# A change to a kernel

A Trainium2 kernel in raw Bass. Each change is traced through the code before it is run; then its result is given, and at the end why.

## The inputs

From the reference program:

~~~python
D_MODEL = 1024
BATCH = 1
SEQ = 512
DEPTH = 2
GRID_W = 64
CHUNK = 128
EPS = 1e-6
MIX_WIDTH = D_MODEL
RET_HEADS = 8
RET_DH = (MIX_WIDTH // 2) // RET_HEADS
RET_WIDTH = RET_HEADS * RET_DH
ROPE_BASE = 10000.0
NA_HEADS = 8
NA_DH = (MIX_WIDTH // 2) // NA_HEADS
NA_WIDTH = NA_HEADS * NA_DH
NA_WIN_R = 8
NA_WIN_C = 16
NA_QBLK = 16
AB_IN_DIM = 4 * RET_WIDTH + 3 * NA_WIDTH
SSD_INNER = 2 * D_MODEL
SSD_HEADDIM = 64
SSD_HEADS = SSD_INNER // SSD_HEADDIM
SSD_GROUPS = 4
SSD_HPG = SSD_HEADS // SSD_GROUPS
SSD_STATE = 128
SSD_CONV = 5
SSD_XBC = SSD_INNER + 2 * SSD_GROUPS * SSD_STATE
SSD_IN_DIM = SSD_INNER + SSD_XBC + 2 * SSD_HEADS
FFN_DIM = 2816
FFN_CONV = 3
N_EVEN = (DEPTH + 1) // 2
N_ODD = DEPTH // 2
CHUNK_2 = 64
N_MIXERS = 4
N_A = len(range(0, DEPTH, N_MIXERS))
N_B = len(range(1, DEPTH, N_MIXERS))
N_C = len(range(2, DEPTH, N_MIXERS))
N_D = len(range(3, DEPTH, N_MIXERS))
Q_BLOCK = 128
MLA_HEADS = 16
MLA_NOPE = 64
MLA_ROPE = 32
MLA_V = 64
def setup_inputs(seed=0):
    out = dict(first_inputs(seed))
    for name, value in second_inputs(seed + 1).items():
        if name != "x":
            out[name + "_2"] = value
    return out
def setup_inputs(seed=0):
    import zlib
    import numpy as np
    out = dict(_drawn_inputs(seed))
    spreads = {}
    factors = {'c_conv_b': 2.952,
     'norm_mix_2': 6.07,
     'norm_ffn_2': 3.682,
     'mla_q_norm_2': 8.0,
     'mla_kv_norm_2': 8.0,
     'mla_q_gain_2': 8.0,
     'mla_k_gain_2': 8.0,
     'mlstm_head_norm_2': 8.0}
    for name, (base, spread) in spreads.items():
        noise = np.random.default_rng([zlib.crc32(name.encode()), seed]).standard_normal(out[name].shape)
        drawn = base * np.exp(spread * noise) if base else spread * noise
        out[name] = __import__('jax').numpy.asarray(drawn.astype(out[name].dtype))
    for name, factor in factors.items():
        out[name] = (out[name] * factor).astype(out[name].dtype)
    return out
~~~

## The kernel

This version passes the check below. Parts that the changes do not touch are left out, as marked.

~~~python
import math
from contextlib import ExitStack
import numpy as np
import concourse.bass as bass
from concourse import mybir
F32 = mybir.dt.float32
F32R = mybir.dt.float32r
ALU = mybir.AluOpType
ACT = mybir.ActivationFunctionType
AX = mybir.AxisListType
P = 128
SEQ = 512
DM = 1024
KT = DM // P
NT = SEQ // P
EPS = 1e-6
HD = 64
# ... lines 18 to 55 left out
TABLES = {"base": [("ident", P), ("ones", P)],
# ... lines 57 to 61 left out
def shape_tables():
# ... lines 63 to 73 left out
    def angles(half, base_row, rows):
        inv = (f(1.0) / (f(10000.0) ** (np.arange(half, dtype=f) / f(half)))).astype(f)
        ang = np.arange(SEQ, dtype=f)[:, None] * inv[None, :]
        cos, sin = np.cos(ang).T.astype(f), np.sin(ang).T.astype(f)
# ... lines 78 to 81 left out
    cos, sin = angles(32, 0, P)
# ... lines 83 to 99 left out
class At:
    def __init__(self, base, r=None, step=4):
        self.base, self.r, self.step = base, r, step
    def __add__(self, k):
        return At(self.base + k, self.r, self.step)
    def half(self):
        return At(self.base // 2, self.r, self.step // 2)
    def quarter(self):
        return At(self.base // 4, self.r, self.step // 4)
    def value(self, mult=1, plus=0):
        b = self.base * mult + plus
        return b if self.r is None else self.r * (self.step * mult) + b
def tiles(eng, lo, hi, group=4):
# ... lines 113 to 120 left out
def build(nc, A, stop=None):
    with ExitStack() as ctx:
        sems = {}
        def sem(name):
            if name not in sems:
                sems[name] = ctx.enter_context(nc.semaphore(name))
            return sems[name]
# ... lines 128 to 144 left out
        mT, m_at = place("mT", KT * SEQ)
        rstd, _ = place("rstd", SEQ)
        sq, _ = place("sq", 2 * SEQ)
# ... lines 148 to 156 left out
        bank = [ctx.enter_context(nc.psum_tensor(f"bank{i}", [P, SEQ], F32)) for i in range(8)]
        def tile(m, lo=0, hi=P):
            if isinstance(m, At):
                if m.r is None:
                    m = m.base
                else:
                    return arena[lo:hi, bass.ds(m.value(SEQ), SEQ)]
            return arena[lo:hi, m * SEQ:(m + 1) * SEQ]
# ... lines 165 to 183 left out
        AB_T = table_map("ab", 28 * SEQ)
# ... lines 185 to 189 left out
        def const(v, lo=0, hi=P):
# ... lines 191 to 199 left out
        act_order, dve_order = ordered("act_order"), ordered("dve_order")
# ... lines 201 to 268 left out
        def act_rsqrt(act, src, dst, scale, eps, done, lo=0, hi=P):
# ... lines 270 to 288 left out
        def act_square(act, m):
            act.activation(mt(m), xt(m), ACT.Square).then_inc(sem("norm_sq"), 1)
# ... lines 291 to 407 left out
        def act_high(act, name, k):
            src, ready, _ = MIXERS[name]
            ready(act, k)
            if k.base >= 2:
                act.wait_ge(sem("w_used"), k.value(1, FIRST[name] - 1))
            c = (k.base % 2) * SEQ
            act.activation(ahi[:, c:c + SEQ], src(k), ACT.Copy).then_inc(sem("a_hi"), 1)
        def dve_low_part(dve, name, k):
            dve.wait_ge(sem("a_hi"), k.value(1, A0[name] + 1))
            c = (k.base % 2) * SEQ
            dve.tensor_tensor(alo[:, c:c + SEQ], MIXERS[name][0](k), ahi[:, c:c + SEQ], ALU.subtract).then_inc(sem("a_lo"), 1)
# ... lines 419 to 440 left out
        def pe_down(pe, name, K, d, free):
            b0 = FIRST[name]
            order = BANKS_FREED.get(name, (4, 5, 6, 7, 0, 1, 2, 3))
            def part(k, m):
                return pe_product(pe, name, k, m)
            if name in FIRST_ROWS:
                pe_down_first(pe, name)
            last = K - 1 if d < 4 else K - 2
            for lo, hi in ((2, last),) if name in FIRST_ROWS else ((0, 1), (1, last)):
                for k in tiles(pe, lo, hi):
                    pe.wait_ge(sem("a_lo"), k.value(1, A0[name] + 1))
                    pe.wait_ge(sem("w_lo"), k.value(1, b0 + 1))
                    for m in order if lo == 0 else range(KT):
                        if lo == 0:
                            free(pe, m)
                        mm = part(k, m)
                    mm.then_inc(sem("w_used"), 1)
            skew = K - 1 - last
            for s in range(KT + 2 * skew):
# ... lines 460 to 463 left out
                if skew and s < KT:
                    mm = part(At(K - 2), s)
                    if s == KT - 1:
                        mm.then_inc(sem("w_used"), 1)
                if s >= 2 * skew:
                    m = s - 2 * skew
                    part(At(K - 1), m).then_inc(sem("down_done" if m < KT - 1 else "w_used"), 1)
            if d < 4:
                pe_post(pe, d)
        def pe_down_first(pe, name):
            for k, lo, hi in FIRST_ROWS[name]:
# ... lines 475 to 478 left out
                pe_row(pe, name, k, lo, hi)
        def pe_row(pe, name, k, lo, hi):
            if lo == 0:
                pe.wait_ge(sem("a_lo"), A0[name] + k + 1)
                pe.wait_ge(sem("w_lo"), FIRST[name] + k + 1)
            for m in BANKS_FREED[name][lo:hi]:
                if k == 0:
                    MIXERS[name][2](pe, m)
                mm = pe_product(pe, name, At(k), m)
            if hi == KT:
                mm.then_inc(sem("w_used"), 1)
# ... lines 490 to 500 left out
        def act_post(act, name, K, d):
            act_split(act, At(FIRST[name] + K + 1))
            for m in range(KT):
                wait_down(act, name, K, d, m)
                act.activation(post_sq(m), bank[m][:, :], ACT.Square).then_inc(sem("post_sq"), 1)
# ... lines 506 to 519 left out
        def dve_post(dve, name, K, d, g, g0):
# ... lines 521 to 524 left out
            for m in range(1, KT - 1):
                dve.wait_ge(sem("post_sq"), 8 * d + m + 1)
                ins = dve.tensor_tensor(post_sq(0), post_sq(0), post_sq(m), ALU.add)
                if m < KT - 2:
                    dve_order(dve, ins)
# ... lines 530 to 534 left out
            for m in range(KT + 2):
                if m == 0:
                    dve.tensor_tensor(mt(0), mt(0), rstd[:, :], ALU.mult).then_inc(sem("post_unit"), 1)
                    dve.wait_ge(sem("post_unit"), 8 * d + 1)
                    dve.tensor_tensor(xt(0), xt(0), mt(0), ALU.add).then_inc(sem("x_ready"), 1)
# ... lines 540 to 547 left out
        def pool_post(pool, d):
            for m in range(1, KT):
                pool.wait_ge(sem("post_unit"), 8 * d + m + 1)
                pool.tensor_tensor(xt(m), xt(m), mt(m), ALU.add).then_inc(sem("x_ready"), 1)
        def dve_add(dve, name, K, d):
            for m in range(KT + 1):
                if m < KT:
                    wait_down(dve, name, K, d, m)
                    dve.tensor_tensor(xt(m), xt(m), bank[m][:, :], ALU.add).then_inc(sem("x_ready"), 1)
# ... lines 557 to 560 left out
        D_OF = {"ab_out": (0, 8), "down0": (1, 22), "c_out": (2, 16), "down1": (3, 22),
                "mla_o": (4, 8), "mlp_down0": (5, 32), "ml_out": (6, 8), "mlp_down1": (7, 32)}
# ... lines 563 to 567 left out
        def cbuf(m):
            c = (m.base % 4) * SEQ
            return mT[:, c:c + SEQ]
        def ubuf(m):
            c = (4 + m.base % 4) * SEQ
            return mT[:, c:c + SEQ]
        def act_ffn_up(act, f):
            b0 = FIRST[f"up{f}"]
            for lo, hi in ((0, 4), (4, 40), (40, 44)):
                for m in tiles(act, lo, hi):
# ... lines 578 to 581 left out
                    if lo == 40 and m.base >= 42:
                        act_high(act, f"down{f}", At(m.base - 42))
# ... lines 584 to 591 left out
        def dve_ffn_up(dve, f):
            b0 = FIRST[f"up{f}"]
            for lo, hi in ((0, 4), (4, 40), (40, 44)):
                for m in tiles(dve, lo, hi):
# ... lines 596 to 599 left out
                    if lo == 40 and m.base >= 42:
                        dve_low_part(dve, f"down{f}", At(m.base - 42))
# ... lines 602 to 606 left out
                    dve.scalar_tensor_tensor(out=c[:, 1:SEQ], in0=u[:, 0:SEQ - 1], scalar=col("fw", m + 132 * f),
                                             in1=c[:, 1:SEQ], op0=ALU.mult, op1=ALU.add).then_inc(sem("ffn_left"), 1)
                    dve.wait_ge(sem("ffn_left"), m.value(1, 44 * f + 1))
                    dve.scalar_tensor_tensor(out=c[:, 0:SEQ - 1], in0=u[:, 1:SEQ], scalar=col("fw", m + (132 * f + 88)),
                                             in1=c[:, 0:SEQ - 1], op0=ALU.mult, op1=ALU.add).then_inc(sem("ffn_conv"), 1)
# ... lines 612 to 618 left out
        def act_mlp_up(act, f):
            b0 = FIRST[f"mlp_up{f}"]
            for lo, hi in ((0, 4), (4, MLP_TILES - 4), (MLP_TILES - 4, MLP_TILES)):
                for m in tiles(act, lo, hi):
# ... lines 623 to 626 left out
                    if lo == MLP_TILES - 4 and m.base >= MLP_TILES - 2:
                        act_high(act, f"mlp_down{f}", At(m.base - MLP_TILES + 2))
                    act.wait_ge(sem("mlp_relu"), m.value(1, 32 * f + 1))
                    act.activation(tile(m), tile(m), ACT.Square).then_inc(sem("mlp_hidden"), 1)
        def dve_mlp_up(dve, f):
            b0 = FIRST[f"mlp_up{f}"]
            for lo, hi in ((0, 4), (4, MLP_TILES - 4), (MLP_TILES - 4, MLP_TILES)):
                for m in tiles(dve, lo, hi):
# ... lines 635 to 638 left out
                    if lo == MLP_TILES - 4 and m.base >= MLP_TILES - 2:
                        dve_low_part(dve, f"mlp_down{f}", At(m.base - MLP_TILES + 2))
# ... lines 641 to 647 left out
        def dve_softplus(dve, k, y, t, stages=(0, 1, 2, 3)):
# ... lines 649 to 652 left out
            if 1 in stages:
                dve.wait_ge(sem("sp_exp"), k + 1)
                dve.tensor_scalar(w, u, 1.0, None, ALU.add).then_inc(sem("sp_w"), 1)
                dve.wait_ge(sem("sp_w"), 2 * k + 1)
                dve_order(dve, dve.tensor_scalar(c, w, 1.0, None, ALU.subtract))
                dve.tensor_tensor(c, u, c, ALU.subtract).then_inc(sem("sp_w"), 1)
            if 2 in stages:
                dve.wait_ge(sem("sp_w"), 2 * k + 2)
                dve.wait_ge(sem("sp_ln"), 2 * k + 2)
                dve_order(dve, dve.tensor_tensor(c, c, r, ALU.mult))
            if 3 in stages:
                dve_order(dve, dve.tensor_tensor(l, l, c, ALU.add))
                dve.scalar_tensor_tensor(out=y, in0=y, scalar=0.0, in1=l, op0=ALU.max, op1=ALU.add)\
# ... lines 666 to 677 left out
        def pe_scores(pe, n0, items, n, before):
            before(pe, n)
            if n:
                pe.wait_ge(sem("item_max"), n0 + n)
            it = items[n]
            for e in range(2):
                pe.matmul(bank[e][:, 0:it["w"]], it["q"][e], it["k"][e], start=True, stop=True)\
                    .then_inc(sem("item_scored"), 1)
# ... lines 686 to 688 left out
        def pe_softmax(pe, n0, items, soft, turned, turn_banks, first, before, hook, begun, part=None):
            N = len(items)
            lo, hi = part or (0, N + 3)
            def turn(n):
                w = items[n]["w"]
                first(pe, n)
                if n >= 2:
                    pe.wait_ge(sem("item_turned"), n0 + n - 1)
                for e in range(2):
                    pe.wait_ge(sem("item_normed"), 2 * (n0 + n) + e + 1)
                    out, at = turn_at(turn_banks, n, e, w)
                    for c in range(0, w, P):
                        mm = pe.transpose(out[:, at + c:at + c + P], soft(n, e)[:, c:c + P], ident)
                mm.then_inc(sem("item_transposed"), 1)
            def values(n):
                it = items[n]
                w = it["w"]
                pe.wait_ge(sem("item_turned"), n0 + n + 1)
                it["free"](pe)
                for c in range(w // P):
                    for e in range(2):
                        a = e * w + c * P
                        mm = pe.matmul(it["out"][e], it["v"][e][c], turned(n)[:, a:a + P], start=c == 0, stop=c == w // P - 1)
                mm.then_inc(sem("item_valued"), 1)
            for n in range(lo, hi):
                if begun <= n < N:
                    pe_scores(pe, n0, items, n, before)
                if n >= 3:
                    values(n - 3)
                if 0 <= n - 2 < N:
                    turn(n - 2)
                hook(pe, n)
        def act_softmax(act, n0, items, soft, turned, turn_banks, collect, hook, part=None):
            N = len(items)
            lo, hi = part or (0, N + 3)
            for n in range(lo, hi):
                if n >= 3:
                    collect(act, n - 3)
                if 0 <= n - 2 < N:
                    m = n - 2
                    w = items[m]["w"]
                    act.wait_ge(sem("item_transposed"), n0 + m + 1)
                    if m >= 2:
                        act.wait_ge(sem("item_valued"), n0 + m - 1)
                    if 2 * w <= SEQ:
                        ins = act.activation(turned(m)[:, 0:2 * w], bank[turn_banks(m)[0]][:, 0:2 * w], ACT.Copy)
                    else:
                        for e in range(2):
                            ins = act.activation(turned(m)[:, e * w:e * w + w], bank[turn_banks(m)[e]][:, 0:w], ACT.Copy)
                    ins.then_inc(sem("item_turned"), 1)
                if n < N:
                    w = items[n]["w"]
                    act.wait_ge(sem("item_max"), n0 + n + 1)
                    for e in range(2):
                        act.activation(soft(n, e)[:, 0:w], soft(n, e)[:, 0:w], ACT.Exp, bias=stat(0, n, e),
                                       scale=items[n]["scale"][e], accum_out=stat(1, n, e)).then_inc(sem("item_exp"), 1)
                hook(act, n)
        def dve_softmax(dve, n0, items, soft, ready, hook, part=None):
            N = len(items)
            lo, hi = part or (0, N + 1)
            for n in range(lo, hi):
                if n < N:
                    it = items[n]
                    w = it["w"]
                    ready(dve, n)
                    if n >= 3:
                        dve.wait_ge(sem("item_transposed"), n0 + n - 2)
                    for e in range(2):
                        dve.wait_ge(sem("item_scored"), 2 * (n0 + n) + e + 1)
                        dve_order(dve, dve.tensor_tensor_reduce(out=soft(n, e)[:, 0:w], in0=bank[e][:, 0:w], in1=it["bias"][e],
                                                                scale=1.0, scalar=NEG, op0=ALU.add, op1=ALU.max,
                                                                accum_out=stat(2, n, e)))
                    if it["minus"] is None:
                        dve.tensor_scalar(stat(0, n, 0, 2), stat(2, n, 0, 2), -1.0, None, ALU.mult).then_inc(sem("item_max"), 1)
                    else:
                        dve.tensor_tensor(stat(0, n, 0, 2), stat(2, n, 0, 2), it["minus"], ALU.mult).then_inc(sem("item_max"), 1)
                if n >= 1:
                    m = n - 1
                    w = items[m]["w"]
                    dve.wait_ge(sem("item_exp"), 2 * (n0 + m) + 2)
                    dve_order(dve, dve.reciprocal(stat(3, m, 0, 2), stat(1, m, 0, 2)))
                    for e in range(2):
                        dve.tensor_scalar(soft(m, e)[:, 0:w], soft(m, e)[:, 0:w], stat(3, m, e), None, ALU.mult)\
                            .then_inc(sem("item_normed"), 1)
                hook(dve, n)
# ... lines 774 to 776 left out
        RV, RG, NQ, NK, NV = 8, 12, 16, 20, 24
# ... lines 778 to 781 left out
        ab = {n: arena[:, a:a + w] for (n, w), a in zip(TABLES["ab"], [AB_T[n] for n, _ in TABLES["ab"]])}
        AB_FREE = NA_BIAS + NA_HEADS * RPB_READ
        def ret_table(h):
            w = WIDE - 1
            if h // 2 % 2 == 0:
                return mT[:, 2304 + h % 2 * w:2304 + (h % 2 + 1) * w]
            return over_hn[:, 3072 + 7 * SEQ:3072 + 7 * SEQ + w] if h % 2 == 0 else arena[:, AB_FREE:AB_FREE + w]
        def ret_arg(h):
            return mT[:, 2048 + h % 2 * P:2048 + (h % 2 + 1) * P]
        def ret_probs(s, e):
            a = (s % 2 * 2 + e) * SEQ
            return mT[:, a:a + SEQ]
# ... lines 794 to 800 stand in the diff
        def na_turn_banks(n):
            return (2 + n % 2,)
        def na_table(h, v):
            a = (h // 2 % 2 * 2 + h % 2) * 768 + v * 256
            return over_hn[:, a:a + 256]
        def act_ab_up(act):
            for lo, hi in ((0, 4), (4, 12), (12, 16), (16, 20), (20, 28)):
                for m in tiles(act, lo, hi):
# ... lines 809 to 814 left out
                    if lo == 12:
                        act.wait_ge(sem("ab_read"), m.value(1, 1))
# ... lines 817 to 825 left out
        def dve_ab_up(dve):
            for lo, hi in ((0, 4), (4, 16), (16, 20), (20, 28)):
                for m in tiles(dve, lo, hi) if lo < 20 else map(At, range(lo, hi)):
# ... lines 829 to 832 left out
                    if lo < 16:
                        dve_scaled(dve, "ab_in", m, 0, tile(m), "ab_read")
                    else:
                        dve_scaled(dve, "ab_in", m, 0, tile(m).rearrange("p (c r) -> p r c", r=ROWS), "ab_read",
                                   HD ** -0.5 if lo == 16 else None, "p (r c) -> p r c")
                    if lo == 0 and m.base == 3:
                        dve_ret_decays(dve)
                    if lo == 16 and m.base in (17, 18):
                        dve_ret_arg(dve, m.base - 17)
                    if lo == 20:
                        dve_rotary(dve, m.base - 20)
        def pe_turn_value(pe, i):
            if i == 0:
                pe.wait_ge(sem("ab_read"), 12)
            if i == 4:
                pe.wait_ge(sem("ab_read"), 28)
            if i >= 2:
                pe.wait_ge(sem("v_turned"), i - 1)
            at = i * P if i < 4 else SHIFT[i - 4]
            for j in range(4):
                mm = pe.transpose(bank[6 + i % 2][:, j * P:(j + 1) * P],
                                  tile((RV if i < 4 else NV) + j)[:, at:at + P], ident)
            mm.then_inc(sem("v_banked"), 1)
        def act_turn_values(act, lo, hi):
            for i in range(lo, hi):
# ... lines 858 to 869 stand in the diff
                dve.wait_ge(sem("ab_read"), 8)
            t = mT[:, (2 + n % 2) * SEQ:(3 + n % 2) * SEQ]
            dve.wait_ge(sem("rot_turned"), n + 1)
# ... lines 873 to 892 stand in the diff
                pe.wait_ge(sem("ret_probs"), 2 * s + 2)
                if s == 0:
                    pe.wait_ge(sem("v_turned"), 4)
                if t == 0 and j >= 2:
                    pe.wait_ge(sem("ret_out"), j - 1)
                for e in range(2):
                    lo, hi = rows(e)
                    c = t * SEQ + (2 * j + e) * HD
                    mm = pe.matmul(bank[2 + j % 2][lo:hi, :], vs_ret[:, c:c + HD], ret_probs(s, e), start=t == 0, stop=t == 3)
                mm.then_inc(sem("ret_valued"), 1)
# ... lines 903 to 914 stand in the diff
            dve_order(dve, dve.tensor_scalar(lg, lg, -1.0, None, ALU.mult))
            dve_softplus(dve, 0, lg, [over_a[:, i * 16:(i + 1) * 16] for i in range(5)])
            dve.tensor_scalar(stats[:, 20:28], lg[:, 0:8], -1.0, None, ALU.mult).then_inc(sem("ret_arg"), 1)
        def dve_ret_arg(dve, h):
# ... lines 919 to 922 left out
            mid = ab["dist"][:, 384:512]
            dve_order(dve, dve.tensor_scalar(ret_arg(h), mid, col("lgam", 8 + h), -1.0, ALU.mult, ALU.mult))
            dve.scalar_tensor_tensor(out=ret_arg(h), in0=mid, scalar=col("lgam", h), in1=ret_arg(h),
                                     op0=ALU.mult, op1=ALU.max).then_inc(sem("ret_arg"), 1)
        def act_ret_table(act, h):
            t, dist = ret_table(h), ab["dist"]
            if h == 2:
                act.wait_ge(sem("w_used"), FIRST["ab_in"] + 28)
            if h >= 4:
                act.wait_ge(sem("ret_probs"), 8 * (h // 2 - 1))
# ... lines 933 to 936 left out
        def dve_retention(dve):
            for s in range(16):
                j, t = divmod(s, 4)
                for e in range(2):
                    h = 2 * j + e
                    dve.wait_ge(sem("ret_table"), h + 1)
# ... lines 943 to 953 stand in the diff
                    act_ret_table(act, 2 * j + 2)
# ... lines 955 to 964 stand in the diff
                    pe.wait_ge(sem("ret_out"), j + 1)
                    pe.wait_ge(sem("ret_probs"), 32)
                    pe.matmul(bank[4][:, :], ab["blk64"], tile(RV + j), start=True, stop=True).then_inc(sem("gn_mean"), 1)
                if s == 3:
                    pe.wait_ge(sem("gn_sq"), j + 1)
                    pe.matmul(bank[5][:, :], ab["blk64"], sq[:, 0:SEQ], start=True, stop=True).then_inc(sem("gn_var"), 1)
        def gn_dve(dve, n):
            for j, s in gn_steps(n):
                y = tile(RV + j)
                if s == 1:
                    dve.wait_ge(sem("gn_mean"), j + 1)
                    dve.tensor_tensor(y, y, bank[4][:, :], ALU.subtract).then_inc(sem("gn_centered"), 1)
                if s == 5:
                    dve.wait_ge(sem("gn_rstd"), j + 1)
                    dve.wait_ge(sem("ret_gate"), j + 1)
                    dve_order(dve, dve.tensor_tensor(y, y, rstd[:, :], ALU.mult))
                    dve.scalar_tensor_tensor(out=y, in0=y, scalar=col("gn_g", j), in1=tile(RG + j), op0=ALU.mult,
# ... lines 982 to 992 stand in the diff
                        act.wait_ge(sem("gn_done"), j)
                    act_rsqrt(act, bank[5][:, :], rstd[:, :], 1.0, EPS, "gn_rstd")
        def na_free(n):
            j, b = divmod(n, 4)
# ... lines 997 to 1002 stand in the diff
        def na_item(n):
            j, b = divmod(n, 4)
            chunks = [SHIFT.index(KEY0[b]), SHIFT.index(KEY0[b] + P)]
            return {"w": 256, "q": [tile(NQ + j, *rows(e))[:, b * P:(b + 1) * P] for e in range(2)],
                    "k": [tile(NK + j, *rows(e))[:, KEY0[b]:KEY0[b] + 256] for e in range(2)],
                    "bias": [na_table(2 * j + e, (0, 1, 1, 2)[b]) for e in range(2)], "scale": [1.0] * 2, "minus": None,
                    "v": [[vs_na[:, i * SEQ + (2 * j + e) * HD:i * SEQ + (2 * j + e + 1) * HD] for i in chunks] for e in range(2)],
                    "out": [bank[6 + j % 2][rows(e)[0]:rows(e)[1], b * P:(b + 1) * P] for e in range(2)], "free": na_free(n)}
# ... lines 1011 to 1017 stand in the diff
        def na_collect(act, n):
            if n % 4 == 3:
                j = n // 4
                act.wait_ge(sem("item_valued"), n + 1)
                act.activation(tile(NV + j).rearrange("p (r c) -> p c r", r=ROWS),
                               bank[6 + j % 2][:, :].rearrange("p (c r) -> p c r", r=ROWS), ACT.Copy)\
                    .then_inc(sem("na_out"), 1)
        def pool_na_tables(pool):
# ... lines 1026 to 1033 stand in the diff
                    pool.tensor_tensor(wide(na_table(h, v), [8, SPAN], [1, ROWS]),
# ... lines 1035 to 1040 stand in the diff
                    pe_turn_value(pe, m - 16)
                if m >= 20:
# ... lines 1043 to 1069 stand in the diff
            else:
                eng.wait_ge(sem("na_out"), k.base - 3)
        def ab_src(k):
# ... lines 1073 to 1079 stand in the diff
                pe.wait_ge(sem("item_turned"), 16)
            if m >= 6:
                pe.wait_ge(sem("na_out"), m - 3)
        XC, BM, CM = 16, 32, 36
        SSD_FREE = SSD_T["stepF"]
# ... lines 1085 to 1100 left out
        def ssd_raised(h, n=1):
            if h < 2:
                return arena[:, (14 + h) * SEQ:(14 + h + n) * SEQ]
            return mT[:, (h % 4) * SEQ:(h % 4 + n) * SEQ]
        def ssd_back(h):
            if h < 2:
                return tile(10 + h)
            return mT[:, (4 + h % 2) * SEQ:(5 + h % 2) * SEQ]
# ... lines 1109 to 1119 left out
        def ssd_squares(j):
            return sq[:, SEQ:2 * SEQ] if j % 4 == 1 else sq[:, 0:SEQ]
# ... lines 1122 to 1125 left out
        def pe_c_up(pe):
            def between(pe, m):
                pe_dt(pe, {6: 0, 8: 1, 12: 2}.get(m))
# ... lines 1129 to 1164 left out
        def dve_c_up(dve):
            def taps(m, between=None):
                c, u = cbuf(m), ubuf(m)
                dve.wait_ge(sem("c_center"), m.value())
                for i, (tap, s) in enumerate(((1, -1), (0, -2), (3, 1), (4, 2))):
# ... lines 1170 to 1172 left out
                    dve.scalar_tensor_tensor(out=o, in0=a, scalar=col("cw", m + (24 * tap - 1)), in1=o, op0=ALU.mult,
                                             op1=ALU.add).then_inc(sem("c_conv" if i == 3 else "c_tap"), 1)
# ... lines 1175 to 1204 left out
        def dve_dt(dve, m):
            if m == 0:
                dve.wait_ge(sem("c_read"), 1)
                dve_order(dve, dve.tensor_scalar(ssd_dt, ssd_dt, col("dtb", 0, 0, 64), None, ALU.add))
# ... lines 1209 to 1261 left out
        def pool_decays(pool):
            pool.wait_ge(sem("cs_row"), 2)
            pool.dma_start(A["cs"], ssd_cs).then_inc(sem("rows_stored"), 16)
            def raised(h):
# ... lines 1266 to 1270 left out
                for d, out in enumerate((ssd_raised(h), ssd_back(h))):
                    ins = pool.tensor_tensor(out.rearrange("p (t j) -> p t j", t=NT),
                                             ssd_row(h, d).rearrange("p (t j) -> p t j", t=NT),
                                             wide(ssd_bias(h, 0, d), [64, NT], [0, P]), ALU.add)
# ... lines 1275 to 1283 left out
            def added(j):
# ... lines 1285 to 1287 left out
                if j % 4:
                    pool.tensor_tensor(ssd_squares(1), ssd_squares(1), ssd_squares(0), ALU.add).then_inc(sem("ssd_added"), 1)
# ... lines 1290 to 1323 left out
        def pe_ssd(pe):
            def value(q):
# ... lines 1326 to 1331 left out
                for e in range(2):
                    c = ((2 * j + e) % 8) * HD
                    mm = pe.matmul(bank[6 + j % 2][e * HD:e * HD + HD, :], ssd_x(t)[:, c:c + HD],
# ... lines 1335 to 1375 left out
        def act_ssd(act):
            def square(j):
# ... lines 1378 to 1382 left out
                act.activation(ssd_squares(j), tile(XC + j), ACT.Square).then_inc(sem("ssd_sq"), 1)
# ... lines 1384 to 1418 left out
            act_high(act, "c_out", At(0))
            act_high(act, "c_out", At(1))
# ... lines 1421 to 1430 left out
        def dve_ssd(dve):
            def skip(j):
                y = tile(XC + j)
                dve.wait_ge(sem("ssd_valued"), 4 * (j + 1))
                dve.scalar_tensor_tensor(out=y, in0=y, scalar=col("dskip", j), in1=bank[6 + j % 2][:, :], op0=ALU.mult,
                                         op1=ALU.add).then_inc(sem("ssd_y"), 1)
# ... lines 1437 to 1484 left out
        def krope(lo=0, hi=P):
# ... lines 1486 to 1528 left out
        def act_latent_squares(act, i):
            a, b, _, _ = RMS[i]
            for m in range(a, b):
# ... lines 1532 to 1534 left out
                act.activation(latent_sq(m), tile(32 + m), ACT.Square).then_inc(sem("mla_sq"), 1)
# ... lines 1536 to 1563 left out
        def dve_rope_key(dve, stage):
# ... lines 1565 to 1569 left out
            else:
# ... lines 1571 to 1574 left out
                dve.tensor_tensor(krope(), krope(), mla_sin(), ALU.add).then_inc(sem("krope"), 1)
# ... lines 1576 to 1685 left out
        def act_mla_proj(act):
            def square_pair(s, src):
                if s >= 3:
                    act.wait_ge(sem("head_sum"), s - 2)
                act.activation(pair_squares(s), src[:, :], ACT.Square).then_inc(sem("pair_read"), 1)
            def read(i):
# ... lines 1692 to 1694 left out
                if kind == "rope":
                    act.activation(q_rope(j), src[:, :], ACT.Copy, scale=col("qgr")).then_inc(sem("rope_read"), 1)
                    for x, mask in enumerate(("even32", "odd32")):
                        if j >= 2:
                            act.wait_ge(sem("pair_sq"), 2 * (j - 2) + x + 1)
                        act.activation(rope_squares(j, x), src[:, :], ACT.Square, scale=col(mask)).then_inc(sem("rope_read"), 1)
# ... lines 1701 to 1740 left out
        def pool_mla(pool):
            for s in range(16):
# ... lines 1743 to 1748 left out
                pool.tensor_tensor(pair_squares(s), pair_squares(s), other, ALU.add).then_inc(sem("pair_sq"), 1)
# ... lines 1750 to 1815 left out
        def mla_collect(act, n):
            if n % 4 == 3:
                j = n // 4
                act.wait_ge(sem("item_valued"), len(NA_ITEMS) + n + 1)
                act.activation(over_hn[:, j * SEQ:(j + 1) * SEQ], bank[4 + j % 2][:, :], ACT.Copy).then_inc(sem("mla_out"), 1)
        def nothing(eng, n=None):
            pass
        def pe_mla_soft(pe, part):
# ... lines 1824 to 1838 left out
            def hook(pe, n):
                for k, lo, hi in {32: ((0, 0, 2),), 33: ((0, 2, 3), (1, 0, 1)), 34: ((1, 1, 3),)}.get(n, ()):
                    pe_row(pe, "mla_o", k, lo, hi)
            pe_softmax(pe, len(NA_ITEMS), MLA_ITEMS, mla_soft, mla_turned, mla_turn_banks, first, before, hook, 0, part)
        def act_mla_soft(act, part):
            def hook(act, n):
                if 8 <= n < 12:
                    act_split_quarter(act, FIRST["mla_o"] + 1, n - 8)
                if n in (30, 31):
                    act_high(act, "mla_o", At(n - 30))
            act_softmax(act, len(NA_ITEMS), MLA_ITEMS, mla_soft, mla_turned, mla_turn_banks, mla_collect, hook, part)
        def dve_mla_soft(dve, part):
            def hook(dve, n):
                if 12 <= n < 16:
                    dve_split_quarter(dve, FIRST["mla_o"] + 1, n - 12)
                if n in (30, 31):
                    dve_low_part(dve, "mla_o", At(n - 30))
            def ready(dve, n):
                if n == 0:
                    dve.wait_ge(sem("q_scaled"), 2)
            dve_softmax(dve, len(NA_ITEMS), MLA_ITEMS, mla_soft, ready, hook, part)
# ... lines 1860 to 1872 left out
        def mla_banks(pe, m):
            n0 = len(NA_ITEMS)
# ... lines 1875 to 1885 left out
        vs_ml = mT
# ... lines 1887 to 1902 left out
        def ml_gate_start(n):
            return {0: 0, 3: 1, 6: 2, 8: 3, 10: 4, 12: 5, 14: 6}.get(n)
        def ml_gate_end(n):
            return {2: 0, 4: 1, 7: 2, 9: 3, 11: 4, 13: 5, 15: 6}.get(n)
# ... lines 1907 to 1925 left out
        def pe_ml_up(pe):
            def between(pe, m):
                pe_ml_gates(pe, {5: 0, 6: 1, 8: 2}.get(m))
# ... lines 1929 to 1943 left out
        def dve_ml_gates(dve, m):
            if m == 1:
                dve.wait_ge(sem("ml_c"), 1)
                dve_order(dve, dve.tensor_scalar(ml_g, ml_g, GATE_CAP, None, ALU.mult))
                dve_order(dve, dve.tensor_scalar(ml_f, ml_g, -1.0, None, ALU.mult))
            if m <= 4:
                dve_softplus(dve, 2, ml_f, ml_tmp, (m - 1,))
        def dve_ml_weights(dve):
# ... lines 1952 to 1954 left out
            dve.tensor_tensor(w_s.rearrange("p (t g) -> p t g", t=NT), cv, gv, ALU.add).then_inc(sem("ml_w"), 1)
# ... lines 1956 to 1995 left out
        def pool_ml(pool):
# ... lines 1997 to 2002 left out
            for h in range(ML_HEADS):
                pool.wait_ge(sem("ml_sq"), 2 * h + 2)
                pool.tensor_tensor(sq[:, 0:SEQ], sq[:, 0:SEQ], sq[:, SEQ:2 * SEQ], ALU.add).then_inc(sem("ml_added"), 1)
        def ml_bank(h, i):
            return bank[2 + 3 * (h % 2) + i]
        def pe_ml_total(pe, h):
            pe.wait_ge(sem("ml_added"), h + 1)
            pe.matmul(ml_bank(h, 2)[:, :], ones, sq[:, 0:SEQ], start=True, stop=True).then_inc(sem("ml_sum"), 1)
# ... lines 2011 to 2054 left out
        def act_ml(act):
# ... lines 2056 to 2064 left out
            def squares(h):
                for i in range(2):
                    act.wait_ge(sem("ml_h"), 2 * h + i + 1)
                    if h:
                        act.wait_ge(sem("ml_sum"), h)
                    act.activation(sq[:, i * SEQ:(i + 1) * SEQ], tile(8 + 2 * h + i), ACT.Square).then_inc(sem("ml_sq"), 1)
# ... lines 2071 to 2082 left out
            for n in range(16):
# ... lines 2084 to 2097 left out
                if n >= 6 and t == 2:
                    squares(h - 1)
# ... lines 2100 to 2103 left out
            act_high(act, "ml_out", At(0))
            act_high(act, "ml_out", At(1))
# ... lines 2106 to 2108 left out
            squares(3)
# ... lines 2110 to 2112 left out
        def dve_ml_gate(dve, h):
            dve.wait_ge(sem("ml_rstd"), h + 1)
            for i in range(2):
                y = tile(8 + 2 * h + i)
                dve_order(dve, dve.scalar_tensor_tensor(out=y, in0=y, scalar=col("hnorm", 2 * h + i), in1=ml_r(h),
# ... lines 2118 to 2120 left out
        def dve_ml(dve):
# ... lines 2122 to 2128 left out
            def clamp(n):
# ... lines 2130 to 2132 left out
                dve.tensor_scalar(ml_clamped(n), bc_ml[:, h * SEQ + t * P:h * SEQ + (t + 1) * P],
                                  w_s[:, t * 4 + h:t * 4 + h + 1], CAP, ALU.add, ALU.min).then_inc(sem("ml_clamped"), 1)
# ... lines 2135 to 2142 left out
            for n in range(16):
# ... lines 2144 to 2165 left out
                if n == 14:
                    dve_ml_gate(dve, 1)
                    dve_low_part(dve, "ml_out", At(0))
# ... lines 2169 to 2171 left out
            dve_low_part(dve, "ml_out", At(1))
# ... lines 2173 to 2190 left out
        def hidden(kind, base):
            def ready(eng, k):
                eng.wait_ge(sem(kind), k.value(1, base + 1))
            return ready
        def hidden_banks(kind, total):
            def free(pe, m):
                if m < 4:
                    pe.wait_ge(sem(kind), total - 3 + m)
# ... lines 2199 to 2211 stand in the diff
            return 2
        def act_out(act, name):
            d, K = D_OF[name]
            act_down(act, name, K, begun(name))
            if d < 4:
# ... lines 2217 to 2247 left out
        def _(pool):
# ... lines 2249 to 2251 left out
            pool.dma_start(arena[:, AB_T["blk64"]:AB_T["blk64"] + TABLE_WORDS["ab"]], A["t_ab"])\
# ... lines 2253 to 2272 left out
        def _(act):
# ... lines 2274 to 2278 left out
            act_ab(act)
            act_out(act, "ab_out")
# ... lines 2281 to 2291 left out
            act_out(act, "mla_o")
# ... lines 2293 to 2300 left out
        def _(dve):
# ... lines 2302 to 2305 left out
            dve_ab(dve)
            dve_out(dve, "ab_out")
# ... lines 2308 to 2316 left out
            dve_out(dve, "mla_o")
# ... lines 2318 to 2326 left out
        def _(pe):
            pe_ab_up(pe)
            pe_ab(pe)
            pe_out(pe, "ab_out")
# ... lines 2331 to 2339 left out
            pe_out(pe, "mla_o")
# ... lines 2341 to 2347 left out
def lay_out(inp):
# ... lines 2349 to 2371 left out
    ukv = a("mla_w_ukv_2")[0].reshape(KV_RANK, MLA_HEADS // 2, 2, 2, HD).transpose(0, 1, 3, 2, 4)
# ... lines 2373 to 2398 left out
    parts = {"mix_pre": by_feature(a("norm_mix_pre")), "mix_post": by_feature(a("norm_mix_post")),
# ... lines 2400 to 2403 left out
             "dskip": by_feature(np.repeat(a("c_d_skip")[0], HD)), "cnorm": by_feature(a("c_norm_g")),
# ... lines 2405 to 2432 left out
~~~

## The check

Each version is built for the chip and then run in the instruction-level simulator with its race detector on. The run must end, and the outputs must be finite and agree with the reference within bounds. A version can fail by a data race, a semaphore race, a deadlock, NaN or inf, wrong values, a read of memory that it has not written, or a refusal by the build. The simulator fills memory that was never written with NaN and refuses most reads of bytes that still belong to an earlier tile.

## Change 1, to the kernel above

~~~diff
--- before.py
+++ after.py
@@ -794,7 +794,7 @@
         def ret_minus(h):
             return stats[:, 20 + h:21 + h]
         def na_soft(n, e):
-            a = (0, 512, 2560)[n % 3] + e * 256
+            a = (2560, 0, 512)[n % 3] + e * 256
             return mT[:, a:a + 256]
         def na_turned(n):
             return mT[:, 3072 + n % 2 * SEQ:3072 + (n % 2 + 1) * SEQ]
@@ -858,12 +858,13 @@
                 act.wait_ge(sem("v_banked"), i + 1)
                 dst = vs_ret[:, i * SEQ:(i + 1) * SEQ] if i < 4 else vs_na[:, (i - 4) * SEQ:(i - 3) * SEQ]
                 act.activation(dst, bank[6 + i % 2][:, :], ACT.Copy).then_inc(sem("v_turned"), 1)
+        ROTARY = (0, 4, 1, 5, 2, 6, 3, 7)
         def pe_rotary(pe, n):
             if n == 0:
                 pe.wait_ge(sem("tables_loaded"), 16)
             else:
                 pe.wait_ge(sem("rot_done"), n)
-            pe.matmul(bank[4 + n % 2][:, :], ab["rot"], tile(n), start=True, stop=True).then_inc(sem("rot_turned"), 1)
+            pe.matmul(bank[4 + n % 2][:, :], ab["rot"], tile(ROTARY[n]), start=True, stop=True).then_inc(sem("rot_turned"), 1)
         def dve_rotary(dve, n):
             if n == 0:
                 dve.wait_ge(sem("tables_loaded"), 16)
@@ -873,20 +874,25 @@
             if n >= 2:
                 dve.wait_ge(sem("rot_done"), n - 1)
             dve.tensor_tensor(t, bank[4 + n % 2][:, :], ab["sin"], ALU.mult).then_inc(sem("rot_sin"), 1)
-            dve_order(dve, dve.tensor_tensor(tile(n), tile(n), ab["cos"], ALU.mult))
+            x = tile(ROTARY[n])
+            dve_order(dve, dve.tensor_tensor(x, x, ab["cos"], ALU.mult))
             dve.wait_ge(sem("rot_sin"), n + 1)
-            dve.tensor_tensor(tile(n), tile(n), t, ALU.add).then_inc(sem("rot_done"), 1)
+            dve.tensor_tensor(x, x, t, ALU.add).then_inc(sem("rot_done"), 1)
         def rows(h):
             return (h % 2) * HD, (h % 2) * HD + HD
+        def ret_bank(s, e):
+            return bank[(6 if s == 14 else 4 * (s % 2)) + e]
         def pe_retention(pe):
             def scores(s):
                 j, t = divmod(s, 4)
-                pe.wait_ge(sem("rot_done"), 8 if s else 5)
+                pe.wait_ge(sem("rot_done"), 2 * j + 2)
+                if s == 14:
+                    pe.wait_ge(sem("v_turned"), 11)
                 if s >= 2:
                     pe.wait_ge(sem("ret_probs"), 2 * s - 2)
                 for e in range(2):
                     lo, hi = rows(e)
-                    pe.matmul(bank[4 * (s % 2) + e][:, :], tile(4 + j, lo, hi)[:, t * P:(t + 1) * P], tile(j, lo, hi),
+                    pe.matmul(ret_bank(s, e)[:, :], tile(4 + j, lo, hi)[:, t * P:(t + 1) * P], tile(j, lo, hi),
                               start=True, stop=True).then_inc(sem("ret_scored"), 1)
             def value(s):
                 j, t = divmod(s, 4)
@@ -903,12 +909,12 @@
             for s in range(17):
                 if s < 16:
                     scores(s)
-                else:
-                    pe_scores(pe, 0, NA_ITEMS, 0, na_before)
                 if 1 <= s <= 7:
                     pe_turn_value(pe, s + 3)
                 if s >= 1:
                     value(s - 1)
+                if s in (14, 15):
+                    pe_na(pe, (s - 14, s - 13))
         def dve_ret_decays(dve):
             lg = cols[:, COL["lgam"]:COL["lgam"] + 16]
             dve.wait_ge(sem("cols_loaded"), 16)
@@ -943,11 +949,13 @@
                     dve.wait_ge(sem("ret_scored"), 2 * s + e + 1)
                     if s >= 2:
                         dve.wait_ge(sem("ret_valued"), s - 1)
-                    dve.scalar_tensor_tensor(out=ret_probs(s, e), in0=bank[4 * (s % 2) + e][:, :], scalar=HD ** -0.5,
+                    dve.scalar_tensor_tensor(out=ret_probs(s, e), in0=ret_bank(s, e)[:, :], scalar=HD ** -0.5,
                                              in1=ret_table(h)[:, 384 - t * P:896 - t * P], op0=ALU.mult, op1=ALU.mult)\
                         .then_inc(sem("ret_probs"), 1)
                 if t < 2 and j < 3:
                     dve_ret_arg(dve, 2 * j + 2 + t)
+                if s >= 14:
+                    dve_na(dve, (s - 14, s - 13))
         def act_retention(act):
             for j in range(4):
                 if j < 3:
@@ -955,10 +963,12 @@
                     act_ret_table(act, 2 * j + 3)
                 if j == 0:
                     act_turn_values(act, 4, 11)
+                if j == 3:
+                    act_na(act, (0, 2))
                 act.wait_ge(sem("ret_valued"), 4 * (j + 1))
                 act.activation(tile(RV + j), bank[2 + j % 2][:, :], ACT.Copy).then_inc(sem("ret_out"), 1)
         def gn_steps(n):
-            return [(j, n - 3 * j) for j in range(4) if 0 <= n - 3 * j < 6]
+            return [(j, n - 3 * j - 2) for j in range(4) if 0 <= n - 3 * j - 2 < 6]
         def gn_pe(pe, n):
             for j, s in gn_steps(n):
                 if s == 0:
@@ -982,11 +992,6 @@
                                              op1=ALU.mult).then_inc(sem("gn_done"), 1)
         def gn_act(act, n):
             for j, s in gn_steps(n):
-                if s == 2:
-                    act.wait_ge(sem("gn_centered"), j + 1)
-                    if j:
-                        act.wait_ge(sem("gn_var"), j)
-                    act.activation(sq[:, 0:SEQ], tile(RV + j), ACT.Square).then_inc(sem("gn_sq"), 1)
                 if s == 4:
                     act.wait_ge(sem("gn_var"), j + 1)
                     if j:
@@ -997,6 +1002,7 @@
             def free(pe):
                 if n == 0:
                     pe.wait_ge(sem("v_turned"), 11)
+                    pe.wait_ge(sem("ret_probs"), 30)
                 if b == 0 and j >= 2:
                     pe.wait_ge(sem("na_out"), j - 1)
             return free
@@ -1011,7 +1017,7 @@
         NA_ITEMS = [na_item(n) for n in range(16)]
         def na_before(pe, n):
             if n == 0:
-                pe.wait_ge(sem("ret_probs"), 30)
+                pe.wait_ge(sem("ret_probs"), 26)
         def na_first(pe, n):
             if n < 2:
                 pe.wait_ge(sem("ret_out"), 3 + n)
@@ -1026,8 +1032,16 @@
             pool.wait_ge(sem("tables_loaded"), 16)
             pool.wait_ge(sem("bias_loaded"), 16)
             pool.wait_ge(sem("w_used"), FIRST["ab_in"] + 28)
+            def squares(j):
+                pool.wait_ge(sem("gn_centered"), j + 1)
+                if j:
+                    pool.wait_ge(sem("gn_var"), j)
+                y = tile(RV + j)
+                pool.tensor_tensor(sq[:, 0:SEQ], y, y, ALU.mult).then_inc(sem("gn_sq"), 1)
             for h in range(8):
                 if h >= 4:
+                    if h % 2 == 0:
+                        squares(h // 2 - 2)
                     pool.wait_ge(sem("item_max"), 4 * (h // 2 - 1))
                 for v, shift in enumerate((16, 8, 0)):
                     a = NA_BIAS + h * RPB_READ + shift * 15
@@ -1035,6 +1049,8 @@
                                        wide(arena[:, a:a + 1], [15, SPAN], [1, ROWS]),
                                        wide(ab["namask"][:, v * 256:v * 256 + 1], [8, SPAN], [1, ROWS]), ALU.add)\
                         .then_inc(sem("na_table"), 1)
+            squares(2)
+            squares(3)
         def pe_ab_up(pe):
             def between(pe, m):
                 if 16 <= m < 20:
@@ -1043,27 +1059,40 @@
                     pe_rotary(pe, m - 20)
             pe_up(pe, "ab_in", 0, [(2, 4, None, 0), (4, 16, "ab_read", -3)] + [(m, m + 1, "ab_read", -3) for m in range(16, 28)],
                   between)
-        def pe_ab(pe):
-            pe_retention(pe)
-            pe_softmax(pe, 0, NA_ITEMS, na_soft, na_turned, na_turn_banks, na_first, na_before, gn_pe, 1)
-        def act_ab(act):
-            act_retention(act)
+        def pe_na(pe, part):
+            def hook(pe, n):
+                gn_pe(pe, n)
+                for k, lo, hi in {15: ((0, 0, 1),), 16: ((1, 0, 1), (0, 1, 2)), 17: ((1, 1, 2), (0, 2, 3), (1, 2, 3)),
+                                  18: ((0, 3, 4), (1, 3, 4))}.get(n, ()):
+                    pe_row(pe, "ab_out", k, lo, hi)
+            pe_softmax(pe, 0, NA_ITEMS, na_soft, na_turned, na_turn_banks, na_first, na_before, hook, 0, part)
+        def act_na(act, part):
             def hook(act, n):
                 gn_act(act, n)
-                if n in (14, 15):
-                    act_high(act, "ab_out", At(n - 14))
-            act_softmax(act, 0, NA_ITEMS, na_soft, na_turned, na_turn_banks, na_collect, hook)
-        def dve_ab(dve):
-            dve_retention(dve)
+                if n in (8, 11, 14, 18):
+                    na_collect(act, {8: 3, 11: 7, 14: 11, 18: 15}[n])
+                if n in (10, 13):
+                    act_high(act, "ab_out", At(n // 3 - 3))
+            act_softmax(act, 0, NA_ITEMS, na_soft, na_turned, na_turn_banks, nothing, hook, part)
+        def dve_na(dve, part):
             def ready(dve, n):
                 dve.wait_ge(sem("na_table"), 6 * (n // 4) + 6)
-                if n == 0:
+                if n == 1:
                     dve.wait_ge(sem("ret_valued"), 15)
             def hook(dve, n):
                 gn_dve(dve, n)
-                if n in (14, 15):
-                    dve_low_part(dve, "ab_out", At(n - 14))
-            dve_softmax(dve, 0, NA_ITEMS, na_soft, ready, hook)
+                if n in (11, 14):
+                    dve_low_part(dve, "ab_out", At(n // 3 - 3))
+            dve_softmax(dve, 0, NA_ITEMS, na_soft, ready, hook, part)
+        def pe_ab(pe):
+            pe_retention(pe)
+            pe_na(pe, (2, 19))
+        def act_ab(act):
+            act_retention(act)
+            act_na(act, (2, 19))
+        def dve_ab(dve):
+            dve_retention(dve)
+            dve_na(dve, (2, 17))
         def ab_ready(eng, k):
             if k.base < 4:
                 eng.wait_ge(sem("gn_done"), k.base + 1)
@@ -1073,7 +1102,9 @@
             return tile(RV + k.base) if k.base < 4 else tile(NV + k.base - 4)
         def ab_free(pe, m):
             if m == 4:
-                pe.wait_ge(sem("gn_done"), 4)
+                pe.wait_ge(sem("gn_centered"), 4)
+            if m == 5:
+                pe.wait_ge(sem("gn_rstd"), 4)
             if m == 0:
                 pe.wait_ge(sem("item_max"), 16)
             if m == 2:
@@ -2199,13 +2230,14 @@
             return free
         MIXERS = {"ab_out": (ab_src, ab_ready, ab_free), "c_out": (ssd_src, ssd_ready, ssd_free),
                   "mla_o": (mla_src, mla_ready, mla_banks), "ml_out": (ml_src, ml_ready, ml_banks)}
-        BANKS_FREED = {"ab_out": (4, 5, 0, 1, 2, 3, 6, 7), "mla_o": (0, 1, 4, 2, 3, 6, 7, 5),
+        BANKS_FREED = {"ab_out": (4, 0, 1, 5, 2, 3, 6, 7), "mla_o": (0, 1, 4, 2, 3, 6, 7, 5),
                        "c_out": (5, 3, 2, 1, 0, 6, 7, 4), "ml_out": (1, 2, 3, 4, 5, 6, 0, 7)}
         for f in range(2):
             MIXERS[f"down{f}"] = (tile, hidden("ffn_hidden", 22 * f), hidden_banks("ffn_u", 44 * (f + 1)))
             MIXERS[f"mlp_down{f}"] = (tile, hidden("mlp_hidden", 32 * f), hidden_banks("mlp_relu", 32 * (f + 1)))
         POST = {0: ("mix_post", 0), 1: ("ffn_post", 0), 2: ("mix_post", 8), 3: ("ffn_post", 8)}
-        FIRST_ROWS = {"mla_o": ((0, 3, 5), (1, 3, 5), (0, 5, 8), (1, 5, 8)),
+        FIRST_ROWS = {"ab_out": ((0, 4, 6), (1, 4, 6), (0, 6, 8), (1, 6, 8)),
+                      "mla_o": ((0, 3, 5), (1, 3, 5), (0, 5, 8), (1, 5, 8)),
                       "c_out": ((0, 0, 7), (1, 0, 2), (1, 2, 6), (0, 7, 8), (1, 6, 7), (1, 7, 8)),
                       "ml_out": ((0, 0, 4), (1, 0, 4), (0, 4, 8), (1, 4, 8))}
         def begun(name):
~~~

### Trace

1. Hunks in order.
- `na_soft`: offsets rotate to (2560, 0, 512) in `mT`.
- Rotary: order (0,4,1,5,2,6,3,7) over tiles 0-7. PSUM banks 4 and 5 and the counts of `rot_turned`, `rot_sin` and `rot_done` stay.
- `ret_bank`: step 14 moves to banks 6/7. The scores wait becomes `rot_done` 2j+2, and step 14 adds `v_turned` 11.
- `pe_retention`, `dve_retention` and `act_retention` run attention items 0 and 1 early.
- `gn_steps` shifts by 2. The squares move from ScalarE to Pool (`sq`, `gn_sq`).
- `na_free` and `na_before` get counts 30 and 26.
- `pe_na`, `act_na` and `dve_na` hold new hooks: collects at 8, 11, 14, 18 and early rows of `ab_out`.
- `ab_free`, `BANKS_FREED` and `FIRST_ROWS` change for `ab_out`.

2. Rotary data. Trip n=0 turns tile 0, n=1 tile 4, n=2 tile 1, n=7 tile 7. PE waits `rot_done` n before trip n. The DVE waits `rot_turned` n+1 before it rewrites `x`, so PE has read the tile. Scores for j read tiles j and 4+j, which are trips 2j and 2j+1. `rot_done` 2j+2 therefore covers the data: 2 for j=0, 8 for j=3.

3. Rotary banks. The old wait was `8 if s else 5`, so from s=1 it also covered banks 4 and 5. Can `scores(1)` now overwrite a bank that the DVE still reads?
- `scores(1)`: j=0, so the wait is `rot_done` 2. `if s >= 2` skips the `ret_probs` wait. `ret_bank(1, e)` gives banks 4 and 5.
- All eight rotary matmuls come earlier in PE's stream (`if m >= 20: pe_rotary(pe, m - 20)`, m up to 27). Trip 6 wrote bank 4 and trip 7 wrote bank 5.
- `pe_rotary(7)` waits `rot_done` 7. That orders the DVE read of bank 4 by trip 6, so bank 4 is free.
- Bank 5 is read for trip 7 by `dve.tensor_tensor(t, bank[4 + n % 2][:, :], ab["sin"], ALU.mult).then_inc(sem("rot_sin"), 1)`. Its completion shows in `rot_sin` 8 or `rot_done` 8.

4. Does any other PE wait between `pe_rotary(7)` and the e=1 matmul of `scores(1)` imply that read? Retention trip s=0 issues only `scores(0)`, with `rot_done` 2, into banks 0 and 1. Its value call needs s >= 1. Trip s=1 begins with `scores(1)`. `pe_turn_value(4)`, with `ab_read` 28, and `value(0)`, with `ret_probs` 2, come after it. The body of `pe_up` is left out, but the DVE can read trip 7 only after `rot_turned` 8. A wait before that matmul cannot cover the read, and `rot_done` at 8 is waited for nowhere before j=3. If `between` runs ahead of the m=27 product, the remaining work in `pe_up` shows only the `ab_read` wait m-3, which names an earlier DVE read. The bank 5 write is thus unordered with the DVE read.

5. How close are the two in time? After rotary matmul 7, PE has two matmuls into banks 0/1 and one into bank 4 before it starts on bank 5. The DVE needs the semaphore, then a 512-column fp32 read from PSUM. The Trainium skill's PSUM page states that TensorE writing while VectorE accesses the same bank and quadrant raises a collision, and that the hardware does not arbitrate. `scores(1)` at e=1 writes all 128 partitions of bank 5, so every quadrant is shared. The order is missing on any timing.

6. Step 14 and the early items. `scores(14)` writes banks 6/7 after `v_turned` 11, when ScalarE has read all turned values. Item 0 writes banks 0/1 after `ret_probs` 26, which is step 12 done. Step 15 uses banks 4/5 after `ret_probs` 28, step 13 done. The first value product goes into bank 6 after `ret_probs` 30, step 14 done. These close.

7. Soft buffers. Item 0 takes `mT` 2560:3072, inside the tables of heads 4/5, whose readers are DVE steps 8 to 11. Item 0's softmax on the DVE comes after step 14, whose wait for `ret_valued` 13 covers those steps. Item 1 takes 0:512, read by `value(14)`; `if n == 1: dve.wait_ge(sem("ret_valued"), 15)` closes it. Item 2 at 512 lies in the same probabilities and is later. Step 15's probabilities sit at 1024:2048, untouched.

8. Is there a wait cycle at the join? PE issues item 0 in trip 14 and `scores(15)` with `value(14)` in trip 15, then item 1 after `item_max` 1. The DVE gives `item_max` 1 after step 14's probabilities, does step 15, then item 1 with `ret_valued` 15. ScalarE takes items 0 and 1, then `ret_valued` 16. PE's trip 16 needs `ret_probs` 32, already given. No cycle.

9. Group norm. PE mean j=0 is at n=2, DVE centering at n=3, Pool `squares(0)` at h=4, PE variance at n=5. DVE item 8 needs `na_table` 18, which needs `gn_centered` 1 and `item_max` 4, both earlier. For h=6: `gn_centered` 2 at n=6, `gn_var` 1 at n=5, `item_max` 8; item 12 needs 24. `squares(3)` needs centering at n=12 and feeds PE n=14. It closes. Pool touches only SBUF, so it is legal there.

10. Collects and rows. PE `values(8)` is at trip 11 and waits `na_out` 1, given at ScalarE trip 8 after `item_valued` 4 from PE trip 6. `act_high` at 10 and 13 needs `gn_done` 1 and 2, given at DVE trips 7 and 10. The rows start at PE 15: bank 4 after `gn_centered` 4, bank 0 after `item_max` 16, bank 5 after `gn_rstd` 4, given at ScalarE 15. Banks 2 and 3 come later with `item_turned` 16. Each k covers positions 0-3 in the hook and 4-7 in `FIRST_ROWS`. These close.

11. Weighing. The data, the joins and the later banks hold. One access does not: the matmul of `scores(1)` into bank 5 against the DVE's read of the last rotary product, where lowering the wait from 8 to 2 removed the only order. It comes before every other changed part and holds on all schedules as a missing order. The forecast is a data race on a PSUM bank.

Verdict before the run: it fails with a data race (chance of passing: 8 in 100).

### Result

The version failed with a data race.

~~~text
PsumBankConflict: PSUM bank conflict (core 0): DVE READ(bank5) and the earlier PE WRITE(bank5) both use PSUM bank 5, partitions 0-31, and nothing orders them: the earlier instruction is PE instruction #701 and engine DVE is only synchronized with PE instructions through #697.
Prior Instruction I-8799 :  PE Matmult out=[dt.float32@bank5_set:[[512, 128], [1, 512]]] in=[dt.float32@arena_63_set+1542016:[[24094, 64], [1, 512]], dt.float32@arena_63_set+1544192:[[24094, 64], [1, 128]]] start_tensor_calc=True stop_tensor_calc=True tile_size=(64, 128) tile_position=(64, 0)  update:S[ret_scored]++1
Current Instruction I-4313 : DVE TensorTensor wait:S[rot_done]>=6 out=[dt.float32@mT_57_set+1536:[[4096, 128], [1, 512]]] in=[dt.float32@bank5_set:[[512, 128], [1, 512]], dt.float32@arena_63_set+15104:[[24094, 128], [1, 512]]] op=AluOpType.mult  update:S[rot_sin]++1
~~~

## Trying a fix

Steps 3 and 4 found this. PE #701 is the e=1 matmul of `scores(1)` into bank 5; the DVE instruction waiting `rot_done` 6 is rotary trip 7 and knows PE only through #697. The repair must restore `rot_done` 8 before `scores(1)`.

~~~diff
--- before.py
+++ after.py
@@ -886,5 +886,5 @@
             def scores(s):
                 j, t = divmod(s, 4)
-                pe.wait_ge(sem("rot_done"), 2 * j + 2)
+                pe.wait_ge(sem("rot_done"), 8 if s else 2)
                 if s == 14:
                     pe.wait_ge(sem("v_turned"), 11)
~~~

`rot_done` 8 follows trip 7's read of bank 5, and `scores(0)` needs only trips 0 and 1. All eight rotary matmuls precede retention, so the wait closes no cycle. Bank 5 in group norm stays ordered through `item_turned`. The main risk is a second fault hidden so far: the early `ab_out` rows wait `w_lo` for two weight tiles, and the splits that raise it are likely earlier but stand in left-out lines. Chance of passing: 80 in 100.

The patched version passed the check.

The run confirms the repair; the patched version was not run on a chip. The patch cures the fault. The plan said that the repair must restore `rot_done` 8; that is stricter than needed. Bank 5 needs only the end of trip 7's read, which `rot_sin` 8 also reports (not run). `rot_done` 8 waits in addition for the last two DVE instructions of that trip, and at s=1 it holds back the bank 4 matmul too. From s=2 the 8 adds no wait. The forecast's guess at left-out splits met no deadlock. The other hunks passed only together.

## Why change 1 failed

A matmul needs order against earlier readers of the bank and quadrant that it writes as well as against the writers of its inputs. Before the change, `8 if s else 5` supplied both for the rotary tiles and, from s=1, for banks 4 and 5. A chip could be harmed too, if the timing lets the two accesses meet: the Trainium skill's PSUM page says overlapping TensorE and VectorE access to one bank and quadrant raises PSUM_COLLISION without arbitration. A read after the write would get scores instead of the rotary product (not run).

The trace in hindsight. The forecast before the first run was right, and steps 3 and 4 decided it; both hold. Step 11 says that this access comes before every other changed part; that is wrong, since the reordered rotary trips run before `scores(1)`. Step 8 calls `ret_probs` 32 already given at PE's trip 16; nothing that PE waited for before shows that, and `value(15)` may have to wait for it. The DVE gives it in step 15 without needing that trip, so step 8's finding of no cycle stands. Step 5's count, two matmuls into banks 0/1 and one into bank 4, fits #697 to #701. The result settles step 4's doubt about the left-out body of `pe_up`: nothing in it ordered this pair. Step 3's closing of bank 4 covers the rotary read only; earlier users in `pe_up` are unprinted. Steps 6 to 10 named no second fault, and the patched version passed with those parts unchanged.

To carry over. When a wait on a running count is lowered to match the data that an instruction reads, check also which earlier accesses of the memory it writes the old, higher count had covered, and whether another wait still orders them. Here that memory was a matmul's output PSUM bank.
